# A change to a kernel

A Trainium2 kernel in raw Bass. Each change is traced through the code before it is run; then its result is given, and at the end why.

## The inputs

From the reference program:

~~~python
D_MODEL = 1024
BATCH = 1
SEQ = 256
DEPTH = 2
N_MIXERS = 2
N_RET = (DEPTH + 1) // 2
N_LRU = DEPTH // 2
RET_HEADS = D_MODEL // 256
RET_DK = 256
RET_DV = 2 * RET_DK
RET_QK_W = RET_HEADS * RET_DK
RET_V_W = RET_HEADS * RET_DV
RET_CHUNK = 128
ROPE_BASE = 10000.0
LRU_WIDTH = 1536
LRU_BLOCK = 256
LRU_BLOCKS = LRU_WIDTH // LRU_BLOCK
LRU_CONV = 4
LRU_C = 8.0
D_FF = ((8 * D_MODEL // 3 + 255) // 256) * 256
NORM_EPS = 1e-6
DEPTH_2 = 1
GRID_W = 64
CTX_LEN = 256
D_SSD = D_MODEL
SSD_HEADDIM = 64
SSD_HEADS = D_SSD // SSD_HEADDIM
SSD_GROUPS = 4
SSD_HEADS_PER_GROUP = SSD_HEADS // SSD_GROUPS
SSD_STATE = 128
CONV_W = 5
CHUNK = 128
CONV_DIM = D_SSD + 2 * SSD_GROUPS * SSD_STATE
D_FOURIER = D_MODEL // 2
FOURIER_GROUPS = 4
FOURIER_CH = D_FOURIER // FOURIER_GROUPS
D_MIX = D_SSD + D_FOURIER
D_PROJ = D_SSD + CONV_DIM + 2 * SSD_HEADS + D_FOURIER
N_EXPERT_GROUPS = 4
EXPERTS_PER_GROUP = 8
N_EXPERTS = N_EXPERT_GROUPS * EXPERTS_PER_GROUP
TOP_K_INNER = 2
def setup_inputs(seed=0):
    out = dict(first_inputs(seed))
    for name, value in second_inputs(seed + 1).items():
        if name != "x":
            out[name + "_2"] = value
    return out
def setup_inputs(seed=0):
    import zlib
    import numpy as np
    out = dict(_drawn_inputs(seed))
    spreads = {}
    factors = {'lru_gate_b': 14.461,
     'ctx_2': 4.232,
     'norm1_2': 2.885,
     'conv_b_2': 8.0,
     'd_skip_2': 200.0,
     'ssd_norm_2': 3.546,
     'b_rg_2': 21.957,
     'b_re_2': 18.345,
     'norm2_2': 3.251}
    for name, (base, spread) in spreads.items():
        noise = np.random.default_rng([zlib.crc32(name.encode()), seed]).standard_normal(out[name].shape)
        drawn = base * np.exp(spread * noise) if base else spread * noise
        out[name] = jnp.asarray(drawn.astype(out[name].dtype))
    for name, factor in factors.items():
        out[name] = (out[name] * factor).astype(out[name].dtype)
    return out
~~~

## The kernel

This version passes the check below. Parts that the changes do not touch are left out, as marked.

~~~python
from contextlib import ExitStack
import numpy as np
import concourse.bass as bass
from concourse import mybir
F32 = mybir.dt.float32
F32R = mybir.dt.float32r
I32 = mybir.dt.int32
ALU = mybir.AluOpType
ACT = mybir.ActivationFunctionType
AX_X = mybir.AxisListType.X
P = 128
T = 256
D = 1024
KD = D // P
EPS = 1e-6
HEADS, DK, DV = 4, 256, 512
KV = HEADS * DV // P
LW = 1536
KL = LW // P
LCONV = 4
LPAD = LCONV - 1
FF = 2816
KF = FF // P
SH, SP_, SG_, SN = 16, 64, 4, 128
KX, KB = D // P, SG_ * SN // P
# ... lines 26 to 33 left out
UNIT = 4096
BPU = UNIT // P
BPC = 8
# ... lines 37 to 39 left out
ROT = 6
STAT, MODB = 6, 7
# ... lines 42 to 47 left out
VOFF, _n = {}, 0
# ... lines 49 to 57 left out
UNIT_AT, _n = {}, 0
# ... lines 59 to 62 left out
DENSE = _n
CHUNK_AT, _n = {}, 0
for _name, _blocks_of in (("ret_g", KV * KD), ("ret_v", KV * KD), ("ffn_in0", 2 * KF * KD), ("ffn_out0", KF * KD),
# ... lines 66 to 71 stand in the diff
BODY = 12
TILE, _seq = {}, []
# ... lines 74 to 87 left out
_tiles("ret_out", 4)
_mod(1, 2)
_tiles("ffn_in0", 2 * KF // 2)
_tiles("ffn_out0", 4)
_mod(3, 4)
_tiles("lru_u", KL // 2)
_tiles("lru_y", KL // 2)
_tiles("lru_gate", KL)
_mod(5, 6, 7)
_tiles("lru_out", 4)
_mod(8, 9)
_tiles("ffn_in1", 2 * KF // 2)
_tiles("ffn_out1", 4)
# ... lines 101 to 130 left out
_tiles("dft", 3 * FG)
# ... lines 132 to 134 left out
for _n, _item in enumerate(_seq):
    TILE[_item] = _n
def two_blocks(nc, a, out):
    ctx = ExitStack()
    with ctx:
        def sb(name, shape, dt=F32):
# ... lines 141 to 145 left out
        def sem(name):
            return ctx.enter_context(nc.semaphore(name))
        ps = ctx.enter_context(nc.psum_tensor("ps", [P, 8, 512], F32))
        base = {}
        ring = [sb(f"ring{s}", [P, UNIT]) for s in range(RING)]
        X = sb("X", [P, KD, T])
        ones = sb("ones", [P, P])
# ... lines 153 to 156 left out
        cst = sb("cst", [P, 2560])
        lnb = sb("lnb", [P, T])
        rstd = sb("rstd", [P, T])
# ... lines 160 to 162 left out
        act2 = sb("act2", [P, 2, 512])
# ... lines 164 to 167 left out
        HM = sb("HM", [P, 2 * KD, T])
        SQ = sb("SQ", [P, KD, T])
        work = sb("work", [P, 13888])
        H, M = HM[:, 0:KD, :], HM[:, KD:2 * KD, :]
# ... lines 172 to 174 left out
        def cut(v, *dims):
            if len(dims) == 1:
                return v
            if len(dims) == 2:
                return v.rearrange("p (a b) -> p a b", b=dims[1])
            return v.rearrange("p (a b c) -> p a b c", b=dims[1], c=dims[2])
        def at(off, *dims, of=None):
            return cut((work if of is None else of)[:, off:off + int(np.prod(dims))], *dims)
        def col(name, i=0, n=1, rows=P):
            return vec[0:rows, VOFF[name][0] + i:VOFF[name][0] + i + n]
# ... lines 185 to 189 left out
        omv = at(48, 8, 2, of=small)
        osd, ors = small[:, 64:72], small[:, 72:80]
        rcos, rsin = cst[:, 0:512], cst[:, 512:1024]
# ... lines 193 to 199 stand in the diff
        ret_lo = [over("work", off, f"ret_lo{n}", CHUNK) for n, off in enumerate((1024, 3072, 12288))]
        RET_CHUNKS = CHUNK_AT["ffn_in0"][0]
        def part_hi(n):
# ... lines 203 to 208 stand in the diff
        sp8, nsp8 = small[:, 96:96 + KL], small[:, 108:108 + KL]
        lsp = at(120, 3, KL, of=small)
# ... lines 211 to 248 left out
        bank_full = [sem(f"bank_full{i}") for i in range(ROT)]
        bank_read = [sem(f"bank_read{i}") for i in range(ROT)]
# ... lines 251 to 257 stand in the diff
            "m_ready", "even_head", "y_ready", "exp_arg", "exp_ready", "msk_ready", "route_ready", "moe_init",
            "eq_ready", "sel_ready", "gath_full", "xg_ready", "sc_full", "sc_free", "gu_full", "gs_ready",
            "hs_ready", "ht_full", "ht_ready", "y_full", "yp_ready", "out_done", "dve_step", "act_step")}
        def bank(t):
            return ps[:, t % ROT, :]
        def await_room(pe, t):
            if t >= ROT:
                pe.wait_ge(bank_read[t % ROT], t // ROT)
        def await_full(eng, t):
            eng.wait_ge(bank_full[t % ROT], t // ROT + 1)
        def await_read(eng, t):
            eng.wait_ge(bank_read[t % ROT], t // ROT + 1)
        def chunks_by(name, j):
# ... lines 271 to 286 stand in the diff
            sp.dma_start(vec[:, :], a["vec"]).then_inc(s["ld_vec"], 16)
            sp.dma_start(X[:, :, :], a["x"]).then_inc(s["ld_x"], 16)
            for u in range(DENSE):
                if u >= RING:
                    sp.wait_ge(slot_used[u % RING], u // RING)
                sp.dma_start(ring[u % RING][:, :], a["dense"][u]).then_inc(slot_full[u % RING], 16)
            def expert_round(r):
                with sp.Fori(0, EXPERT_UNITS // BODY) as b:
                    for j in range(BODY):
                        u = DENSE + j
                        sp.wait_ge(slot_used[u % RING], b * (BODY // RING) + r * (EXPERT_UNITS // RING) + u // RING)
# ... lines 298 to 300 left out
            sp.wait_ge(s["route_ready"], 1)
            n_rounds = sp.value_load(rounds[0:1, 0:1], min_val=1, max_val=T // CAP)
# ... lines 303 to 309 stand in the diff
        def _(pool):
            pool.dma_start(cst[:, :], a["ret_cst"]).then_inc(s["ld_ret"], 16)
            pool.dma_start(iota[:, :], a["glob"][:, 0:CAP]).then_inc(s["ld_glob"], 16)
# ... lines 313 to 318 stand in the diff
            pool.wait_ge(s["tok6_ready"], 1)
            pool.dma_start(wfour, a["wfour"]).then_inc(s["ld_wfour"], 16)
            pool.wait_ge(s["y_ready"], KX)
            pool.dma_start(wroute, a["wroute"]).then_inc(s["ld_route"], 16)
        @block.tensor
        def _(pe):
            left = []
            def weights(name, i):
                u = UNIT_AT[name, i]
                pe.wait_ge(slot_full[u % RING], 16 * (u // RING + 1))
                if 0 < u < DENSE - 1:
                    left.append(slot_used[(u - 1) % RING])
                return ring[u % RING]
            def mm(o, l, r, start, stop, inc=None):
                i = pe.matmul(o, l, r, start=start, stop=stop)
                if left:
                    assert inc is None
                    i.then_inc(left.pop(), 1)
                elif inc is not None:
                    i.then_inc(inc, 1)
            def gemm(name, tile, mtiles, ktiles, src, ready=None, cols=T, per=2, first_block=0, first_tile=0):
                for m in range(mtiles):
                    t = TILE[tile, first_tile + m // per]
                    if m % per == 0:
                        await_room(pe, t)
                    for c in range(ktiles):
# ... lines 345 to 347 left out
                        if m == 0 and ready is not None:
                            ready(c)
                        last = c == ktiles - 1 and (m % per == per - 1 or m == mtiles - 1)
                        mm(bank(t)[:, (m % per) * cols:(m % per + 1) * cols], gemm.w[:, (b % BPU) * P:(b % BPU + 1) * P],
# ... lines 352 to 359 stand in the diff
                    for c in range(ktiles):
                        b = m * ktiles + c
                        if b % BPU == 0:
# ... lines 363 to 371 stand in the diff
                        o = bank(t)[:, (m % 2) * T:(m % 2 + 1) * T]
                        mm(o, wh, hi[:, c, :], c == 0, False)
# ... lines 374 to 379 stand in the diff
                    pe.wait_ge(s["csil_ready"], 1)
                t = TILE["mod", i]
                await_room(pe, t)
                strips = P // STRIP
                for c in range(KD):
                    rows = slice(c % strips * STRIP, (c % strips + 1) * STRIP)
                    mm(bank(t)[rows, :], csil[:, c, :], w[:, c * 512:(c + 1) * 512], c < strips, c >= KD - strips,
                       bank_full[t % ROT] if c == KD - 1 else None)
            def mod_cols(i):
                await_read(pe, TILE["mod", i])
                for m in range(4):
                    n = 2 * (4 * i + m)
                    mm(ps[:, MODB, n:n + 2], act2[:, i % 2, m * P:(m + 1) * P], col("fold", 0, 2), True, True,
                       s["mod_full"] if m == 3 else None)
            def norm_sums(squares):
                for j in range(4):
                    squares(j)
                    for c in (2 * j, 2 * j + 1):
                        mm(ps[:, STAT, 0:T], ones[:, :], SQ[:, c, :], c == 0, c == KD - 1,
# ... lines 399 to 406 stand in the diff
                i.then_inc(bank_full[t % ROT], 1)
            pe.wait_ge(s["ones_set"], 1)
            norm_sums(squares_of_input(0))
            split_gemm("ret_g", KV, KD, in_hi, in_lo, input_split(0), tile="g")
            for h in range(HEADS):
                t = TILE["v", 2 * h]
                await_room(pe, t)
                await_room(pe, t + 1)
                for c in range(KD):
                    if c == 0:
# ... lines 417 to 430 stand in the diff
                t = TILE[f"s{h}", 0]
                await_room(pe, t)
                pe.wait_ge(s["rope_done"], 4 + h + 1)
# ... lines 434 to 438 left out
            def values(h):
# ... lines 440 to 442 left out
                await_room(pe, t0)
                mm(bank(t0), sT[:, h % 2, 0:P], v[:, 0, h * DV:(h + 1) * DV], True, True, bank_full[t0 % ROT])
                await_room(pe, t1)
                mm(bank(t1), sT[:, h % 2, P:T], v[:, 0, h * DV:(h + 1) * DV], True, False)
                mm(bank(t1), sT[:, h % 2, T:T + P], v[:, 1, h * DV:(h + 1) * DV], False, True, bank_full[t1 % ROT])
            def turn_head(h):
                for tau in range(2):
                    t = TILE[f"t{h}", tau]
                    await_room(pe, t)
# ... lines 452 to 458 left out
            for tau in range(2):
# ... lines 460 to 485 stand in the diff
                pe.wait_ge(s["uc_ready"], 2 * n + 2)
                for gate in range(2):
                    t = TILE["lru_gate", 2 * n + gate]
                    await_room(pe, t)
# ... lines 490 to 496 left out
            mod_cols(5)
            mod_rows(7)
# ... lines 499 to 512 stand in the diff
            mod_cols(11)
            norm_sums(squares_of_input(4))
            norm_sums(squares_of_input(5))
            def turn(m):
                pe.wait_ge(s["wt_ready"], m + 1)
                t = TILE["turn", m]
                await_room(pe, t)
                blocks = [wctx[:, m % 2, 0:P], wctx[:, m % 2, P:T]]
                if m < KX:
                    blocks += [xs_lat[:, m, 0:P], xs_lat[:, m, P:T]]
                turned(t, blocks)
# ... lines 524 to 530 stand in the diff
            t = TILE["ssd_dt", 0]
            await_room(pe, t)
# ... lines 533 to 544 left out
            await_room(pe, t)
# ... lines 546 to 549 left out
            i.then_inc(bank_full[t % ROT], 1)
            pe.wait_ge(s["xw_ready"], 4)
            await_read(pe, TILE["turn", KX + KB - 1])
            await_read(pe, TILE["turn", KX + KB - 2])
# ... lines 554 to 562 left out
            for kind, i in head_order():
# ... lines 564 to 576 left out
                else:
# ... lines 578 to 588 left out
                    lo = (i % 4) * SP_
# ... lines 590 to 596 left out
            def fourier(g):
                t = TILE["dft", 3 * g]
                await_room(pe, t)
# ... lines 600 to 605 left out
                await_room(pe, t + 1)
                await_read(pe, t)
                for n, (tau, part, tab) in enumerate(((0, 0, clx), (1, 0, clx), (0, 1, slx), (1, 1, slx))):
                    lo = tau * 256 + part * P
                    mm(bank(t + 1)[:, 0:T], zz[:, g % 2, lo:lo + P], tab[:, tau, :], n == 0, n == 3,
                       bank_full[(t + 1) % ROT] if n == 3 else None)
                await_room(pe, t + 2)
# ... lines 613 to 615 left out
            norm_sums(squares_of_input(6))
# ... lines 617 to 626 stand in the diff
                    tt = TILE["t_tok", 2 * tau + half]
                    await_room(pe, tt)
                    turned(tt, [H[:, 4 * half + c, tau * P:(tau + 1) * P] for c in range(4)])
            await_room(pe, t)
# ... lines 631 to 635 left out
            await_room(pe, t)
# ... lines 637 to 708 left out
        def _(act):
            steps = [0]
            def fn(o, i, f, inc=None, **kw):
                x = act.activation(o, i, f, **kw)
                if inc is not None:
                    x.then_inc(inc, 1)
                return x
            def settle(x):
                x.then_inc(s["act_step"], 1)
                steps[0] += 1
                act.wait_ge(s["act_step"], steps[0])
            def read(t, o, f=ACT.Copy, cols=512, **kw):
                await_full(act, t)
                fn(o, bank(t)[:, 0:cols], f, bank_read[t % ROT], **kw)
            def pairs(v, j):
                return v[:, 2 * j:2 * j + 2, :].rearrange("p a b -> p (a b)")
            def squares(src, ready):
                for j in range(4):
                    ready(j)
                    fn(pairs(SQ, j), pairs(src, j), ACT.Square, s["sq_ready"])
            def inv_rms(n):
                act.wait_ge(s["stats_full"], n + 1)
                if n and n != 9:
                    await_norm(act, n - 1)
                settle(fn(lnb[:, :], ps[:, STAT, 0:T], ACT.Ln, scale=1.0 / D, bias=col("eps")))
                fn(rstd_of(n), lnb[:, :], ACT.Exp, s["rstd_ready"], scale=-0.5)
            def modulated(k, dst, gain, shift):
# ... lines 736 to 741 stand in the diff
                read(TILE["mod", i], act2[:, i % 2, :])
            def mixer_out(name, before=None):
                for j in range(4):
                    t = TILE[name, j]
# ... lines 746 to 755 stand in the diff
                    u, lo = CHUNK_UNIT[n]
                    act.wait_ge(slot_full[u % RING], 16 * (u // RING + 1))
                    if n >= SPLIT:
                        act.wait_ge(s["chunk_used"], n - SPLIT + 1)
                    fn(part_hi(n)[:, :], ring[u % RING][:, lo:lo + CHUNK], ACT.Copy, s["w_hi_ready"])
                chunk[0] = max(chunk[0], upto)
            def input_hi(i):
                for c in range(KD):
                    act.wait_ge(s["h_ready"], KD * i + c + 1)
                    fn(in_hi[:, c, :], H[:, c, :], ACT.Copy, s["in_hi_ready"])
                act.wait_ge(s["in_lo_ready"], KD * (i + 1))
# ... lines 767 to 785 left out
            for j in range(2 * HEADS):
                act.wait_ge(s["omv_ready"], j + 1)
# ... lines 788 to 830 stand in the diff
                    await_full(act, t)
# ... lines 832 to 837 left out
            for n in range(3):
                mod_read(5 + n)
                for i in range(4 * n, 4 * n + 4):
                    if i == 0:
                        await_read(act, TILE["lru_gate", KL - 1])
                        await_read(act, TILE["lru_gate", KL - 2])
                    fn(la[:, i, :], r_tiles(i)[:, 0, :], ACT.Exp, s["a_ready"] if i % 4 == 3 else None,
                       scale=nsp8[:, i:i + 1])
            for n in range(3):
                act.wait_ge(s["a_ready"], n + 1)
                for i in range(4 * n, 4 * n + 4):
                    fn(r_tiles(i)[:, 0, :], r_tiles(i)[:, 0, :], ACT.Tanh, s["th_ready"] if i % 4 == 3 else None,
                       scale=sp8[:, i:i + 1])
            for n in range(3):
# ... lines 852 to 868 stand in the diff
            squares(ctxT, lambda j: None)
            inv_rms(8)
# ... lines 871 to 875 left out
            def padded(m):
                t = TILE["ssd_in", m]
                await_full(act, t)
# ... lines 879 to 890 left out
            def turned_tile(m):
                t = TILE["turn", m]
                await_full(act, t)
# ... lines 894 to 984 left out
        def _(dve):
            steps = [0]
            def settle(x):
                x.then_inc(s["dve_step"], 1)
                steps[0] += 1
                dve.wait_ge(s["dve_step"], steps[0])
            def tt(o, x, y, op, inc=None):
                i = dve.tensor_tensor(out=o, in0=x, in1=y, op=op)
                if inc is not None:
                    i.then_inc(inc, 1)
                return i
# ... lines 996 to 1000 left out
            def stt(o, x, sc, y, op0, op1, inc=None):
                i = dve.scalar_tensor_tensor(out=o, in0=x, scalar=sc, in1=y, op0=op0, op1=op1)
                if inc is not None:
                    i.then_inc(inc, 1)
                return i
            MUL, ADD, SUB, MAX, EQ = ALU.mult, ALU.add, ALU.subtract, ALU.max, ALU.is_equal
# ... lines 1007 to 1016 left out
            def weights_lo(upto):
                for n in range(chunk[0], upto):
                    u, lo = CHUNK_UNIT[n]
                    dve.wait_ge(s["w_hi_ready"], n + 1)
                    tt(part_lo(n)[:, :], ring[u % RING][:, lo:lo + CHUNK], part_hi(n)[:, :].bitcast(F32), SUB,
                       s["w_lo_ready"])
                chunk[0] = max(chunk[0], upto)
            def normed(n, src, dst, gain=None):
                dve.wait_ge(s["rstd_ready"], n + 1)
                for c in range(KD):
                    if gain is None:
# ... lines 1028 to 1041 stand in the diff
                for c in range(KD):
                    dve.wait_ge(s["in_hi_ready"], KD * i + c + 1)
                    tt(in_lo[:, c, :], H[:, c, :], in_hi[:, c, :].bitcast(F32), SUB, s["in_lo_ready"])
            dve.memset(ones[:, :], 1.0).then_inc(s["ones_set"], 1)
# ... lines 1046 to 1073 left out
            def decayed(h):
                t = TILE[f"s{h}", 0]
                await_full(dve, t)
                tt(sT[:, h % 2, :], bank(t)[:, 0:384], decay[:, h, :], MUL, bank_read[t % ROT])
            def head_norm(h):
                for tau in range(2):
                    j, t = 2 * h + tau, TILE[f"o{h}", tau]
                    await_full(dve, t)
# ... lines 1082 to 1088 left out
            def gated(h):
                for tau in range(2):
                    t = TILE[f"t{h}", tau]
                    await_full(dve, t)
# ... lines 1093 to 1095 left out
                    g4 = sg[:, 4 * h:4 * h + 4, tau * P:(tau + 1) * P]
                    tt(g4, g4, cut(bank(t), 4, P), MUL, bank_read[t % ROT])
# ... lines 1098 to 1129 stand in the diff
                    x = stt(uc[:, i, :], upad[:, i, kk:kk + T], wk[kk], uc[:, i, :], MUL, ADD,
                            s["uc_ready"] if kk == LCONV - 1 else None)
# ... lines 1132 to 1135 left out
            await_read(dve, TILE["lru_gate", KL - 1])
            dve.wait_ge(s["uc_ready"], KL)
# ... lines 1138 to 1145 left out
            for n in range(3):
                dve.wait_ge(s["lsq_ready"], n + 1)
                settle(tt(four(li, n), four(li, n), four(uc, n), MUL))
                for i in range(4 * n, 4 * n + 4):
# ... lines 1150 to 1163 stand in the diff
            for n, (chunk, which, gain) in enumerate(((1, 1, "norm1"), (1, 0, "norm1"), (4, 0, "norm2"))):
                i = stt(coef[:, n, :], mod[:, chunk * KD:(chunk + 1) * KD, which], 1.0, col(gain, 0, KD), ADD, MUL)
# ... lines 1166 to 1171 left out
            def conv(m):
                lo = 0 if m < KX + KB else 1
# ... lines 1174 to 1361 left out
            def scatter_add(use0, n0):
                for part in range(4):
                    dve.wait_ge(s["sc_full"], use0 + (n0 + part + 1))
                    m2 = macc[:, 2 * part:2 * part + 2, :]
                    tt(m2, m2, cut(ps[:, 6 + (n0 + part) % 2, :], 2, T), ADD, s["sc_free"])
            def select(lo, par, count):
# ... lines 1368 to 1370 left out
                dve.wait_ge(s["eq_ready"], count)
                tt(cut(SGb[:, par, :], 4, CAP), cut(S2[:, par, :], 4, CAP), gc, MUL, s["sel_ready"])
            select(0, 0, 1)
            with dve.Fori(0, n_rounds) as r:
                with dve.Fori(0, EXPERT_UNITS // BODY) as b:
                    turns = r * (EXPERT_UNITS // BODY) + b
                    for par in range(2):
# ... lines 1378 to 1384 left out
                        dve.tensor_copy(SGt[:, par, :], ps[:, 6 + (5 * par + 4) % 2, 0:T]).then_inc(s["sc_free"], 1)
# ... lines 1386 to 1388 left out
                dve.wait_ge(s["moe_init"], r + 2)
            scatter_add(n_rounds * (5 * NE // 2), 0)
# ... lines 1391 to 1397 stand in the diff
    if n * UNIT != x.shape[1]:
        x = np.concatenate([x, np.zeros((P, n * UNIT - x.shape[1]), x.dtype)], 1)
    return x.reshape(P, n, UNIT).transpose(1, 0, 2)
def _blocks(w, tiles=None):
    kt, mt = w.shape[0] // P, w.shape[1] // P
    x = w.reshape(kt, P, mt, P).transpose(1, 2, 0, 3)
# ... lines 1404 to 1409 stand in the diff
    return np.moveaxis(x.reshape(*x.shape[:-1], -1, P), -1, 0).reshape(P, -1)
def _constants():
# ... lines 1412 to 1440 left out
def _layout(i):
    one = {n: np.asarray(x) for n, x in i.items()}
    wr = one["ret_w_in"][0]
    lo = 2 * HEADS * DK
    hv = HEADS * DV
    ffn_order = [t for j in range(KF // 2) for t in (2 * j, 2 * j + 1, KF + 2 * j, KF + 2 * j + 1)]
# ... lines 1447 to 1457 left out
    parts = {
        "mod": np.concatenate([_units(_rows(one["w_mod_2"][0][:, i * 512:(i + 1) * 512]).reshape(P, -1)) for i in range(MODS)]),
# ... lines 1460 to 1472 stand in the diff
    for e in range(0, NE, 2):
        for name in ("w_eg_2", "w_eu_2", "w_ed_2"):
# ... lines 1475 to 1518 left out
~~~

## The check

Each version is built for the chip and then run in the instruction-level simulator with its race detector on. The run must end, and the outputs must be finite and agree with the reference within bounds. A version can fail by a data race, a semaphore race, a deadlock, NaN or inf, wrong values, a read of memory that it has not written, or a refusal by the build. The simulator fills memory that was never written with NaN and refuses most reads of bytes that still belong to an earlier tile.

## Change 1, to the kernel above

~~~diff
--- before.py
+++ after.py
@@ -66,6 +66,8 @@
                           ("lru_u", KL * KD), ("lru_y", KL * KD), ("ffn_in1", 2 * KF * KD), ("ffn_out1", KF * KD)):
     CHUNK_AT[_name] = _n, _blocks_of // BPC
     _n += _blocks_of // BPC
+CHUNKS = _n
+OUTER = ("ffn_in0", "lru_u", "ffn_in1")
 CHUNK_UNIT = [(UNIT_AT[_name, _i * BPC // BPU], _i * BPC % BPU * P) for _name, (_f, _c) in CHUNK_AT.items()
               for _i in range(_c)]
 EXPERT_UNITS = 3 * NE
@@ -193,7 +195,7 @@
         decay = at(1024, HEADS, 384, of=flat_cst)
         in_hi, in_lo = over("HM", KD * T, "in_hi", KD, T), over("SQ", 0, "in_lo", KD, T)
         hid_hi, hid_lo = over("work", 0, "hid_hi", KF, T), over("work", KF * T, "hid_lo", KF, T)
-        w_at = [("cst", 0), ("work", 2 * KF * T), ("HM", 0)]
+        w_at = [("cst", 0), ("HM", 0), ("work", 2 * KF * T)]
         w_hi = [over(of, off, f"w_hi{n}", CHUNK) for n, (of, off) in enumerate(w_at)]
         w_lo = [over(of, off + CHUNK, f"w_lo{n}", CHUNK) for n, (of, off) in enumerate(w_at)]
         ret_hi = [over(of, off, f"ret_hi{n}", CHUNK) for n, (of, off) in enumerate((("work", 0), ("work", 2048), ("act2", 0)))]
@@ -203,6 +205,7 @@
             return ret_hi[n % SPLIT] if n < RET_CHUNKS else w_hi[(n - RET_CHUNKS) % SPLIT]
         def part_lo(n):
             return ret_lo[n % SPLIT] if n < RET_CHUNKS else w_lo[(n - RET_CHUNKS) % SPLIT]
+        sq2, scaled_up = at(6180, KD, T), at(13312, 2, T)
         upad, uc, gy, li = at(0, KL, LPAD + T), at(3108, KL, T), at(6180, KL, T), at(9252, KL, T)
         la = at(0, KL, T)
         lr_tail = at(12324, KL - KD, T)
@@ -251,7 +254,7 @@
         s = {n: sem(n) for n in (
             "ld_x", "ld_vec", "ld_glob", "ld_ret", "ld_ssd", "ld_ctx", "ld_wdt", "ld_wfour", "ld_route",
             "ones_set", "csil_zero", "csil_ready", "w_hi_ready", "w_lo_ready", "chunk_used", "in_hi_ready", "in_lo_ready",
-            "sq_ready", "stats_full", "rstd_ready", "scaled_ready", "h_ready", "x_ready", "rope_done",
+            "sq_ready", "osq_ready", "sum_ready", "silu_ready", "hid_ready", "gy_ready", "pool_ready", "pool_step", "stats_full", "rstd_ready", "scaled_ready", "h_ready", "x_ready", "rope_done",
             "on_ready", "omv_ready", "osd_ready", "pads_zero", "uc_ready", "lsp_dve", "lsp_act", "a_ready",
             "th_ready", "lsq_arg", "lsq_ready", "go_ready", "mod_full", "mod_ready", "conv_ready", "wt_ready",
             "dt_dve", "dt_act", "dt_ready", "tok6_ready", "xw_ready", "ea_ready", "dec_ready",
@@ -271,16 +274,24 @@
             first, count = CHUNK_AT[name]
             if name == "ret_v":
                 return min(first + 4 * (j + 1) + 2, first + count)
-            blocks = 2 * (j + 1) * (KF if name.startswith("ffn_out") else KD)
-            upto = first + -(-blocks // BPC) + 2
-            return min(upto, first + count) if name.startswith("ffn_out") or name == "lru_y" else upto
+            if name.startswith("ffn_out"):
+                return min(first + -(-2 * (j + 1) * KF // BPC) + 2, CHUNKS)
+            if name in OUTER and j < 4:
+                return first + 10 + j // 2
+            upto = first + 2 * (j + 1) + 2
+            return min(upto, first + count) if name == "lru_y" else upto
         def rstd_of(n):
             return act2[:, 0, 0:T] if n == 9 else rstd[:, :]
-        NORMS = [("h", 0), ("x", 0), ("h", 1), ("x", 1), ("h", 2), ("x", 2), ("h", 3), ("x", 3), ("h", 4), ("h", 5),
-                 ("h", 6), ("h", 7), ("h", 8)]
+        NORMS = [("h", 0), ("x", 0), ("ffn", 0), ("x", 1), ("lru", 0), ("x", 2), ("ffn", 1), ("x", 3), ("h", 1), ("h", 2),
+                 ("h", 3), ("h", 4), ("h", 5)]
         def await_norm(eng, n):
             kind, i = NORMS[n]
-            eng.wait_ge(s["h_ready"] if kind == "h" else s["x_ready"], (KD if kind == "h" else 4) * (i + 1))
+            if kind == "ffn":
+                await_read(eng, TILE[f"ffn_in{i}", KF - 1])
+            elif kind == "lru":
+                eng.wait_ge(s["pool_ready"], KL)
+            else:
+                eng.wait_ge(s["h_ready"] if kind == "h" else s["x_ready"], KD * (i + 1))
         block = ctx.enter_context(nc.Block())
         @block.sync
         def _(sp):
@@ -303,7 +314,7 @@
             with sp.If(n_rounds > 1):
                 with sp.Fori(1, n_rounds) as r:
                     expert_round(r)
-            sp.wait_ge(s["h_ready"], KD * 9)
+            sp.wait_ge(s["h_ready"], KD * 6)
             sp.dma_start(out, H).then_inc(s["out_done"], 16)
             sp.wait_ge(s["out_done"], 16)
         @block.gpsimd
@@ -313,6 +324,27 @@
             pool.dma_start(ident[:, :], a["glob"][:, CAP:CAP + P]).then_inc(s["ld_glob"], 16)
             pool.dma_start(upper[:, :], a["glob"][:, CAP + P:CAP + 2 * P]).then_inc(s["ld_glob"], 16)
             pool.dma_start(wdt[:, :, :], a["wdt"]).then_inc(s["ld_wdt"], 16)
+            steps = [0]
+            def settle(x):
+                x.then_inc(s["pool_step"], 1)
+                steps[0] += 1
+                pool.wait_ge(s["pool_step"], steps[0])
+            def sum_squares(i):
+                for j in range(1, 4):
+                    pool.wait_ge(s["sq_ready"], 4 * i + j + 1)
+                    settle(pool.tensor_tensor(out=sq2[:, 0:2, :], in0=sq2[:, 0:2, :], in1=sq2[:, 2 * j:2 * j + 2, :],
+                                              op=ALU.add))
+                pool.tensor_tensor(out=sq2[:, 0, :], in0=sq2[:, 0, :], in1=sq2[:, 1, :], op=ALU.add).then_inc(
+                    s["sum_ready"], 1)
+            rstd2 = rstd[:, :].unsqueeze(1).to_broadcast([P, 2, T])
+            sum_squares(1)
+            sum_squares(2)
+            pool.wait_ge(s["rstd_ready"], 5)
+            for j in range(KL):
+                await_read(pool, TILE["lru_u", j] if j < KL // 2 else TILE["lru_y", j - KL // 2])
+                v = upad[:, 2 * j:2 * j + 2, LPAD:] if j < KL // 2 else gy[:, 2 * j - KL:2 * j - KL + 2, :]
+                pool.tensor_tensor(out=v, in0=v, in1=rstd2, op=ALU.mult).then_inc(s["pool_ready"], 1)
+            sum_squares(3)
             await_read(pool, TILE["ffn_out1", 3])
             pool.dma_start(cst[:, 0:2048], a["ssd_cst"]).then_inc(s["ld_ssd"], 16)
             pool.dma_start(ctxT, a["ctx"]).then_inc(s["ld_ctx"], 16)
@@ -352,8 +384,17 @@
                            src(c), c == 0, c == ktiles - 1, bank_full[t % ROT] if last else None)
             def input_split(i):
                 return lambda c: pe.wait_ge(s["in_lo_ready"], KD * i + c + 1)
-            def split_gemm(name, mtiles, ktiles, hi, lo, ready=None, tile=None):
-                for m in range(mtiles):
+            behind = [False]
+            def chunk_begin(n):
+                pe.wait_ge(s["w_lo_ready"], n + 1)
+                chunk_end()
+                behind[0] = True
+            def chunk_end():
+                if behind[0]:
+                    left.append(s["chunk_used"])
+                behind[0] = False
+            def split_gemm(name, mtiles, ktiles, hi, lo, ready=None, tile=None, first_m=0):
+                for m in range(first_m, mtiles):
                     t = TILE[tile or name, m // 2]
                     if m % 2 == 0:
                         await_room(pe, t)
@@ -363,9 +404,7 @@
                             weights(name, b // BPU)
                         n = CHUNK_AT[name][0] + b // BPC
                         if b % BPC == 0:
-                            pe.wait_ge(s["w_lo_ready"], n + 1)
-                            if n:
-                                left.append(s["chunk_used"])
+                            chunk_begin(n)
                         if m == 0 and ready is not None:
                             ready(c)
                         wh, wl = (w[:, b % BPC * P:(b % BPC + 1) * P] for w in (part_hi(n), part_lo(n)))
@@ -374,6 +413,24 @@
                         mm(o, wh, lo[:, c, :], False, False)
                         mm(o, wl, hi[:, c, :], False, c == ktiles - 1,
                            bank_full[t % ROT] if c == ktiles - 1 and m % 2 == 1 else None)
+            def outer_gemm(name, i, after):
+                for c in range(KD):
+                    n = CHUNK_AT[name][0] + c
+                    if c * BPC % BPU == 0:
+                        weights(name, c * BPC // BPU)
+                    chunk_begin(n)
+                    pe.wait_ge(s["in_lo_ready"], KD * i + c + 1)
+                    for m in range(BPC):
+                        t = TILE[name, m // 2]
+                        if c == 0 and m % 2 == 0:
+                            await_room(pe, t)
+                        wh, wl = (w[:, m * P:(m + 1) * P] for w in (part_hi(n), part_lo(n)))
+                        o = bank(t)[:, (m % 2) * T:(m % 2 + 1) * T]
+                        mm(o, wh, in_hi[:, c, :], c == 0 and m % 2 == 0, False)
+                        mm(o, wh, in_lo[:, c, :], False, False)
+                        mm(o, wl, in_hi[:, c, :], False, c == KD - 1,
+                           bank_full[t % ROT] if c == KD - 1 and m % 2 == 1 else None)
+                    after(c)
             def mod_rows(i):
                 w = weights("mod", i)
                 if i == 0:
@@ -399,8 +456,21 @@
                            s["stats_full"] if c == KD - 1 else None)
             def squares_of_input(i):
                 return lambda j: pe.wait_ge(s["sq_ready"], 4 * i + j + 1)
-            def squares_of_tiles(name):
-                return lambda j: await_read(pe, TILE[name, j])
+            def squares_of_output(i):
+                return lambda j: pe.wait_ge(s["osq_ready"], 4 * i + j + 1)
+            def next_input(i, name, units):
+                chunk_end()
+                norm_sums(squares_of_output(i))
+                for u in units:
+                    mod_rows(u)
+                def after(c):
+                    if c == 4:
+                        pe.wait_ge(s["sum_ready"], i + 1)
+                        mm(ps[:, STAT, 0:T], ones[:, :], sq2[:, 0, :], True, True, s["stats_full"])
+                    if c == 6:
+                        for u in units:
+                            mod_cols(u)
+                outer_gemm(name, i + 1, after)
             def turned(t, srcs, last=True):
                 for n, src in enumerate(srcs):
                     i = pe.transpose(bank(t)[:, n * P:(n + 1) * P], src, ident[:, :])
@@ -417,14 +487,14 @@
                         weights("ret_v", h)
                     n = CHUNK_AT["ret_v"][0] + 4 * h + c // 2
                     if c % 2 == 0:
-                        pe.wait_ge(s["w_lo_ready"], n + 1)
-                        left.append(s["chunk_used"])
+                        chunk_begin(n)
                     wh, wl = (w[:, c % 2 * 512:(c % 2 + 1) * 512] for w in (part_hi(n), part_lo(n)))
                     for tau in range(2):
                         xh, xl = (x[:, c, tau * P:(tau + 1) * P] for x in (in_hi, in_lo))
                         mm(bank(t + tau), xh, wh, c == 0, False)
                         mm(bank(t + tau), xl, wh, False, False)
                         mm(bank(t + tau), xh, wl, False, c == KD - 1, bank_full[(t + tau) % ROT] if c == KD - 1 else None)
+            chunk_end()
             gemm("ret_q", "q", 8, KD, lambda c: H[:, c, :])
             gemm("ret_k", "k", 8, KD, lambda c: H[:, c, :])
             def scores(h):
@@ -460,26 +530,16 @@
                 for h in range(HEADS):
                     await_read(pe, TILE[f"t{h}", tau])
             gemm("ret_out", "ret_out", KD, KV, lambda c: sg[:, c, :])
-            norm_sums(squares_of_tiles("ret_out"))
-            mod_rows(1)
-            mod_rows(2)
-            mod_cols(1)
-            mod_cols(2)
-            norm_sums(squares_of_input(1))
+            next_input(0, "ffn_in0", (1, 2))
             def ffn(layer):
-                split_gemm(f"ffn_in{layer}", 2 * KF, KD, in_hi, in_lo,
-                           input_split(2 * layer + 1))
+                split_gemm(f"ffn_in{layer}", 2 * KF, KD, in_hi, in_lo, first_m=BPC)
                 split_gemm(f"ffn_out{layer}", KD, KF, hid_hi, hid_lo,
-                           lambda c: await_read(pe, TILE[f"ffn_in{layer}", c // 2 * 2 + 1]))
+                           lambda c: pe.wait_ge(s["hid_ready"], KF // 2 * layer + c // 2 + 1))
             ffn(0)
-            norm_sums(squares_of_tiles("ffn_out0"))
-            mod_rows(3)
-            mod_rows(4)
-            mod_cols(3)
-            mod_cols(4)
-            norm_sums(squares_of_input(2))
-            split_gemm("lru_u", KL, KD, in_hi, in_lo, input_split(2))
+            next_input(1, "lru_u", (3, 4))
+            split_gemm("lru_u", KL, KD, in_hi, in_lo, first_m=BPC)
             split_gemm("lru_y", KL, KD, in_hi, in_lo)
+            chunk_end()
             for n in range(KL // 2):
                 if n % 3 == 0:
                     w = weights("lru_gate", n // 3)
@@ -499,14 +559,10 @@
             mod_cols(6)
             mod_cols(7)
             gemm("lru_out", "lru_out", KD, KL, lambda c: li[:, c, :], lambda c: pe.wait_ge(s["go_ready"], c // 4 + 1))
-            norm_sums(squares_of_tiles("lru_out"))
-            mod_rows(8)
-            mod_rows(9)
-            mod_cols(8)
-            mod_cols(9)
-            norm_sums(squares_of_input(3))
+            next_input(2, "ffn_in1", (8, 9))
             ffn(1)
-            norm_sums(squares_of_tiles("ffn_out1"))
+            chunk_end()
+            norm_sums(squares_of_output(3))
             mod_rows(10)
             mod_rows(11)
             mod_cols(10)
@@ -524,7 +580,7 @@
             for m in range(KX + KB):
                 name, i = ("ssd_xs", m) if m < KX else ("ssd_b", m - KX)
                 gemm(name, "ssd_in", 1, KD, lambda c: hcat[:, c, :],
-                     (lambda c: pe.wait_ge(s["h_ready"], KD * 5 + c + 1)) if m == 0 else None, cols=2 * T, per=1,
+                     (lambda c: pe.wait_ge(s["h_ready"], KD * 2 + c + 1)) if m == 0 else None, cols=2 * T, per=1,
                      first_block=i * KD, first_tile=m)
                 if m >= TURN_LAG:
                     turn(m - TURN_LAG)
@@ -617,10 +673,10 @@
             for g in range(1, FG):
                 fourier(g)
             gemm("mix_out", "mix_out", KD, KX + FG, lambda c: mix[:, c, :],
-                 lambda c: pe.wait_ge(s["h_ready"], KD * 6 + c + 1) if c < KX else await_read(pe, TILE["dft", 3 * (c - KX) + 2]))
+                 lambda c: pe.wait_ge(s["h_ready"], KD * 3 + c + 1) if c < KX else await_read(pe, TILE["dft", 3 * (c - KX) + 2]))
             norm_sums(squares_of_input(7))
             pe.wait_ge(s["ld_route"], 16)
-            pe.wait_ge(s["h_ready"], KD * 8)
+            pe.wait_ge(s["h_ready"], KD * 5)
             t = TILE["route", 0]
             for tau in range(2):
                 for half in range(2):
@@ -736,6 +792,19 @@
                 for c in range(KD):
                     act.wait_ge(s["scaled_ready"], KD * k + c + 1)
                     fn(dst(c), dst(c), ACT.Identity, s["h_ready"], scale=gain(c), bias=shift(c))
+            def next_input(i, name, units):
+                first = CHUNK_AT[name][0]
+                inv_rms(2 * i + 1)
+                for j in range(4):
+                    for c in (2 * j, 2 * j + 1):
+                        act.wait_ge(s["x_ready"], KD * i + c + 1)
+                        fn(in_hi[:, c, :], X[:, c, :], ACT.Identity, s["in_hi_ready"], scale=col("norm_g", (2 * i + 2) * KD + c))
+                    fn(pairs(sq2, j), pairs(X, j), ACT.Square, s["sq_ready"])
+                    weights_hi(first + j + 3)
+                for u in units:
+                    mod_read(u)
+                weights_hi(first + KD)
+                inv_rms(2 * i + 2)
             def mod_read(i):
                 if i >= 2:
                     act.wait_ge(s["mod_full"], i - 1)
@@ -746,10 +815,10 @@
                     if before is not None:
                         before(j)
                     await_full(act, t)
-                    fn(pairs(M, j), bank(t), ACT.Copy)
-                    fn(pairs(SQ, j), bank(t), ACT.Square, bank_read[t % ROT])
+                    fn(pairs(SQ, j), bank(t), ACT.Square, s["osq_ready"])
+                    fn(pairs(M, j), bank(t), ACT.Copy, bank_read[t % ROT])
             def x_after(i):
-                return lambda j: act.wait_ge(s["x_ready"], 4 * i + j + 1)
+                return lambda j: act.wait_ge(s["x_ready"], KD * i + 2 * j + 2)
             chunk = [0]
             def weights_hi(upto):
                 for n in range(chunk[0], upto):
@@ -788,43 +857,32 @@
                 fn(osd[:, j:j + 1], omv[:, j, 1:2], ACT.Sqrt, s["osd_ready"], bias=col("eps"))
             act.wait_ge(s["chunk_used"], RET_CHUNKS - 2)
             mod_read(0)
+            weights_hi(CHUNK_AT["ffn_in0"][0] + 2)
             mixer_out("ret_out")
-            inv_rms(1)
-            mod_read(1)
-            mod_read(2)
-            squares(X, x_after(0))
-            weights_hi(CHUNK_AT["ffn_in0"][0] + 2)
-            inv_rms(2)
-            def ffn(layer, i):
-                input_hi(i)
+            next_input(0, "ffn_in0", (1, 2))
+            def ffn(layer):
                 for j in range(KF // 2):
-                    tg, tu = TILE[f"ffn_in{layer}", 2 * j], TILE[f"ffn_in{layer}", 2 * j + 1]
                     weights_hi(chunks_by(f"ffn_in{layer}", 2 * j))
-                    if j == 0:
-                        act.wait_ge(s["mod_full"], 3 if layer == 0 else 10)
-                    if j >= 2:
-                        await_read(act, tu - 4)
-                    read(tg, act2[:, j % 2, :], ACT.Silu)
+                    await_read(act, TILE[f"ffn_in{layer}", 2 * j])
+                    fn(act2[:, j % 2, :], act2[:, j % 2, :], ACT.Silu, s["silu_ready"])
                 mixer_out(f"ffn_out{layer}", lambda j: weights_hi(chunks_by(f"ffn_out{layer}", j)))
-            ffn(0, 1)
-            inv_rms(3)
-            await_read(act, TILE["ffn_in0", KF - 1])
-            await_read(act, TILE["ffn_in0", KF - 3])
-            mod_read(3)
-            mod_read(4)
-            squares(X, x_after(1))
-            weights_hi(CHUNK_AT["lru_u"][0] + 2)
-            inv_rms(4)
-            input_hi(2)
+            ffn(0)
+            next_input(1, "lru_u", (3, 4))
             act.wait_ge(s["pads_zero"], 1)
             for j in range(KL // 2):
                 t = TILE["lru_u", j]
                 weights_hi(chunks_by("lru_u", j))
                 await_full(act, t)
                 fn(upad[:, 2 * j:2 * j + 2, LPAD:], cut(bank(t), 2, T), ACT.Copy, bank_read[t % ROT])
+            def gelu(j):
+                act.wait_ge(s["pool_ready"], KL // 2 + j + 1)
+                fn(pairs(gy, j), pairs(gy, j), ACT.Gelu_apprx_tanh, s["gy_ready"])
             for j in range(KL // 2):
                 weights_hi(chunks_by("lru_y", j))
-                read(TILE["lru_y", j], pairs(gy, j), ACT.Gelu_apprx_tanh)
+                read(TILE["lru_y", j], pairs(gy, j))
+                if j:
+                    gelu(j - 1)
+            gelu(KL // 2 - 1)
             for n in range(KL // 2):
                 for gate in range(2):
                     t = TILE["lru_gate", 2 * n + gate]
@@ -852,17 +910,11 @@
                 act.wait_ge(s["lsq_arg"], n + 1)
                 u4 = uc[:, 4 * n:4 * n + 4, :].rearrange("p a b -> p (a b)")
                 fn(u4, u4, ACT.Sqrt, s["lsq_ready"])
+            weights_hi(CHUNK_AT["ffn_in1"][0] + 2)
             mixer_out("lru_out")
-            inv_rms(5)
-            mod_read(8)
-            mod_read(9)
-            squares(X, x_after(2))
-            weights_hi(CHUNK_AT["ffn_in1"][0] + 2)
-            inv_rms(6)
-            ffn(1, 3)
+            next_input(2, "ffn_in1", (8, 9))
+            ffn(1)
             inv_rms(7)
-            await_read(act, TILE["ffn_in1", KF - 1])
-            await_read(act, TILE["ffn_in1", KF - 3])
             mod_read(10)
             mod_read(11)
             act.wait_ge(s["ld_ctx"], 16)
@@ -1028,14 +1080,26 @@
                         tt(dst(c), src(c), rstd_of(n), MUL, s["scaled_ready"])
                     else:
                         stt(dst(c), src(c), gain(c), rstd_of(n), MUL, MUL, s["h_ready"])
-            def add_normed(n, gain):
-                dve.wait_ge(s["rstd_ready"], n + 1)
+            rstd2 = rstd[:, :].unsqueeze(1).to_broadcast([P, 2, T])
+            def scaled_output(j):
+                m2 = M[:, 2 * j:2 * j + 2, :]
+                settle(tt(m2, m2, rstd2, MUL))
+            def residual(i, j):
+                for c in (2 * j, 2 * j + 1):
+                    stt(X[:, c, :], M[:, c, :], gain_of(2 * i + 1)(c), X[:, c, :], MUL, ADD, s["x_ready"])
+            def next_input(i, name):
+                first, gain = CHUNK_AT[name][0], gain_of(2 * i + 2)
+                dve.wait_ge(s["rstd_ready"], 2 * i + 2)
+                scaled_output(0)
                 for j in range(4):
+                    residual(i, j)
+                    if j < 3:
+                        scaled_output(j + 1)
                     for c in (2 * j, 2 * j + 1):
-                        i = stt(M[:, c, :], M[:, c, :], gain(c), rstd[:, :], MUL, MUL)
-                    settle(i)
-                    x2 = X[:, 2 * j:2 * j + 2, :]
-                    tt(x2, x2, M[:, 2 * j:2 * j + 2, :], ADD, s["x_ready"])
+                        dve.wait_ge(s["in_hi_ready"], KD * (i + 1) + c + 1)
+                        stt(in_lo[:, c, :], X[:, c, :], gain(c), in_hi[:, c, :].bitcast(F32), MUL, SUB, s["in_lo_ready"])
+                    if j:
+                        weights_lo(first + 3 * j - j // 3)
             def gain_of(i):
                 return lambda c: col("norm_g", i * KD + c)
             def input_lo(i):
@@ -1098,32 +1162,34 @@
             for step, h in ((decayed, 0), (decayed, 1), (head_norm, 0), (decayed, 2), (head_norm, 1), (gated, 0),
                             (decayed, 3), (head_norm, 2), (gated, 1), (head_norm, 3), (gated, 2), (gated, 3)):
                 step(h)
-            add_normed(1, gain_of(1))
             weights_lo(CHUNK_AT["ffn_in0"][0] + 2)
-            normed(2, lambda c: X[:, c, :], lambda c: H[:, c, :], gain_of(2))
+            next_input(0, "ffn_in0")
             def ffn(layer):
-                input_lo(2 * layer + 1)
                 for j in range(KF // 2):
                     tg, tu = TILE[f"ffn_in{layer}", 2 * j], TILE[f"ffn_in{layer}", 2 * j + 1]
+                    hid, hi = cut(act2[:, j % 2, :], 2, T), hid_hi[:, 2 * j:2 * j + 2, :]
+                    weights_lo(chunks_by(f"ffn_in{layer}", 2 * j))
+                    if j == 0:
+                        dve.wait_ge(s["mod_full"], 3 if layer == 0 else 10)
+                        dve.wait_ge(s["rstd_ready"], 4 * layer + 3)
+                    await_full(dve, tg)
+                    tt(hid, cut(bank(tg), 2, T), rstd2, MUL, bank_read[tg % ROT])
                     weights_lo(chunks_by(f"ffn_in{layer}", 2 * j + 1))
-                    await_read(dve, tg)
                     await_full(dve, tu)
-                    hid, hi = cut(act2[:, j % 2, :], 2, T), hid_hi[:, 2 * j:2 * j + 2, :]
-                    settle(tt(hid, hid, cut(bank(tu), 2, T), MUL))
+                    tt(scaled_up, cut(bank(tu), 2, T), rstd2, MUL, bank_read[tu % ROT])
+                    await_read(dve, tu)
+                    dve.wait_ge(s["silu_ready"], KF // 2 * layer + j + 1)
+                    settle(tt(hid, hid, scaled_up, MUL))
                     settle(dve.tensor_copy(hi, hid))
-                    tt(hid_lo[:, 2 * j:2 * j + 2, :], hid, hi.bitcast(F32), SUB, bank_read[tu % ROT])
-                first, count = CHUNK_AT[f"ffn_out{layer}"]
-                weights_lo(first + count)
+                    tt(hid_lo[:, 2 * j:2 * j + 2, :], hid, hi.bitcast(F32), SUB, s["hid_ready"])
+                weights_lo(chunks_by(f"ffn_out{layer}", 3))
             ffn(0)
-            add_normed(3, gain_of(3))
-            weights_lo(CHUNK_AT["lru_u"][0] + 2)
-            normed(4, lambda c: X[:, c, :], lambda c: H[:, c, :], gain_of(4))
-            input_lo(2)
-            await_full(dve, TILE["ffn_out0", 3])
+            next_input(1, "lru_u")
             dve.memset(upad[:, :, 0:LPAD], 0.0).then_inc(s["pads_zero"], 1)
+            first, count = CHUNK_AT["lru_u"][0], CHUNK_AT["lru_u"][1] + CHUNK_AT["lru_y"][1]
             for i in range(KL):
-                weights_lo(chunks_by("lru_u" if i < KL // 2 else "lru_y", i % (KL // 2)))
-                await_read(dve, TILE["lru_u", i // 2])
+                weights_lo(first + min(count, 10 + (5 * i + 4) // 4))
+                dve.wait_ge(s["pool_ready"], i // 2 + 1)
                 wk = [col("lconv_w", kk * KL + i) for kk in range(LCONV)]
                 settle(ts(uc[:, i, :], upad[:, i, 0:T], wk[0], MUL, col("lconv_b", i), ADD))
                 for kk in range(1, LCONV):
@@ -1150,14 +1216,15 @@
                     x = dve.tensor_tensor_scan(uc[:, i, :], la[:, i, :], li[:, i, :], 0.0, MUL, ADD)
                 settle(x)
                 if n == 0:
-                    for j in range(KL // 2):
-                        await_read(dve, TILE["lru_y", j])
+                    dve.wait_ge(s["gy_ready"], KL // 2)
                 tt(four(li, n), four(uc, n), four(gy, n), MUL, s["go_ready"])
-            add_normed(5, gain_of(5))
             weights_lo(CHUNK_AT["ffn_in1"][0] + 2)
-            normed(6, lambda c: X[:, c, :], lambda c: H[:, c, :], gain_of(6))
+            next_input(2, "ffn_in1")
             ffn(1)
-            add_normed(7, gain_of(7))
+            dve.wait_ge(s["rstd_ready"], 8)
+            for j in range(4):
+                scaled_output(j)
+                residual(3, j)
             dve.wait_ge(s["mod_full"], 12)
             bm = col("b_mod", 0, 6 * KD).unsqueeze(2).to_broadcast([P, 6 * KD, 2])
             settle(tt(mod[:, :, :], ps[:, MODB, 0:12 * KD].rearrange("p (a b) -> p a b", b=2), bm, ADD))
@@ -1391,7 +1458,7 @@
             dve.wait_ge(s["sc_free"], n_rounds * (5 * NE // 2) + 6)
             for c in range(KD):
                 stt(X[:, c, :], macc[:, c, :], mod[:, 5 * KD + c, 0:1], X[:, c, :], MUL, ADD,
-                    s["x_ready"] if c % 2 == 1 else None)
+                    s["x_ready"])
             normed(12, lambda c: X[:, c, :], lambda c: H[:, c, :], lambda c: col("final", c))
 def _units(x):
     n = -(-x.shape[1] // UNIT)
@@ -1404,6 +1471,13 @@
     if tiles is not None:
         x = x[:, tiles]
     return _units(x.reshape(P, -1))
+def _outer_blocks(w, tiles=None):
+    kt, mt = w.shape[0] // P, w.shape[1] // P
+    x = w.reshape(kt, P, mt, P).transpose(1, 2, 0, 3)
+    if tiles is not None:
+        x = x[:, tiles]
+    first = x[:, :BPC].transpose(0, 2, 1, 3)
+    return _units(np.concatenate([first.reshape(P, -1), x[:, BPC:].reshape(P, -1)], 1))
 def _rows(w):
     return w.reshape(-1, P, w.shape[1]).transpose(1, 0, 2)
 def _cols(x):
@@ -1460,13 +1534,13 @@
         "ret_q": _blocks(wr[:, 0:D]), "ret_k": _blocks(wr[:, D:lo]), "ret_g": _blocks(wr[:, lo + hv:]),
         "ret_v": np.concatenate([_units(_rows(wr[:, lo + h * DV:lo + (h + 1) * DV]).reshape(P, -1)) for h in range(HEADS)]),
         "ret_out": _blocks(one["ret_w_out"][0]),
-        "lru_y": _blocks(one["lru_w_in"][0][:, 0:LW]), "lru_u": _blocks(one["lru_w_in"][0][:, LW:]),
+        "lru_y": _blocks(one["lru_w_in"][0][:, 0:LW]), "lru_u": _outer_blocks(one["lru_w_in"][0][:, LW:]),
         "lru_gate": np.concatenate(gate_units), "lru_out": _blocks(one["lru_w_out"][0]),
         "ssd_xs": _blocks(wi[:, x0:b0]), "ssd_b": _blocks(wi[:, b0:c0]), "ssd_c": _blocks(wi[:, c0:t0]),
         "ssd_z": _blocks(wi[:, z0:x0]), "ssd_f": _blocks(wi[:, f0:]), "mix_out": _blocks(one["w_out_2"][0]),
     }
     for layer in range(2):
-        parts[f"ffn_in{layer}"] = _blocks(one["ffn_w_in"][layer], ffn_order)
+        parts[f"ffn_in{layer}"] = _outer_blocks(one["ffn_w_in"][layer], ffn_order)
         parts[f"ffn_out{layer}"] = _blocks(one["ffn_w_out"][layer])
     dense = np.concatenate([parts[name][first:first + n] for name, first, n in STREAM])
     experts = []
~~~

### Trace

1. Hunks in order.
- Constants: `CHUNKS`, `OUTER`. `w_at` swaps slots 1 and 2 (cst, H, work).
- New views `sq2` (work 6180..8228) and `scaled_up` (work 13312..13824).
- Semaphores added: `osq_ready`, `sum_ready`, `silu_ready`, `hid_ready`, `gy_ready`, `pool_ready`, `pool_step`.
- `chunks_by`, `NORMS`, `await_norm`: new counts. sync: final `h_ready` is now KD*6.
- gpsimd: sums of squares in `sq2`, scaling of `upad` and `gy` by `rstd`.
- PE: `chunk_begin`/`chunk_end`, `outer_gemm`, `squares_of_output`, `next_input`, `hid_ready` waits, renumbered `h_ready`.
- ACT: `next_input`, SQ before M in `mixer_out`, Silu in `act2`, Gelu in `gy`, earlier `weights_hi`.
- DVE: `scaled_output`, `residual`, `next_input`, new `ffn`, conv pacing, `x_ready` per column.
- Host: `_outer_blocks` for `ffn_in*` and `lru_u`.

2. Space. `work` is 13888 wide. The hidden halves take 2*22*256 = 11264, the weight pair 2*1024 reaches 13312, and `scaled_up` ends at 13824. No allocation grows. Closed.

3. Does slot 1 in H destroy live data? ACT reaches `weights_hi(CHUNK_AT["ffn_in0"][0] + 2)` after the `omv_ready` loop for all heads and after `mod_read(0)`. The `ret_q` and `ret_k` readers of H come before the scores those head outputs depend on. H is free of the printed projections. The weight halves fill HM 0..2048; M and `in_hi` start at 2048. Disjoint.

4. `in_hi` lies over M. Is M[c] read before `in_hi[:, c, :]` replaces it? `residual` reads M[c] and increments `x_ready`; ACT waits `x_ready >= KD*i + c + 1` before that column. `scaled_output(j + 1)` touches only the next pair, whose own `x_ready` is still to come. `in_lo` lies over SQ, and DVE first waits `rstd_ready >= 2*i + 2`, behind the PE sums over SQ. Closed by those two waits.

5. Chunk accounting. `chunk_end()` after `ret_v` queues the last `chunk_used`, and the second `mm` after it posts it. `weights_hi` needs `chunk_used >= n - SPLIT + 1`. The three-entry `w_at` and the old `act.wait_ge(s["chunk_used"], RET_CHUNKS - 2)` agree with SPLIT = 3. With F = RET_CHUNKS, the chunks F and F+1 need F-2 and F-1 uses, both available. The `left` list may hold two entries, but the first `mm` calls of these loops carry no `inc`.

6. The early `weights_hi` also waits for the first `ffn_in0` unit in the ring, before ACT reads the `ret_out` tiles. `RING` and `STREAM` are left out, so ring progress there cannot be settled. With four slots and the order `ret_out`, mod 1, mod 2, `ffn_in0`, it needs `ret_out` unit 2 released, which the start of unit 3 does without ACT. It is not counted as a fault.

7. Banks around `outer_gemm`. Mod 1 and mod 2 plus input tiles 0..3 make six tiles for ROT = 6. The four input tiles follow the four `ret_out` tiles by six places, and ACT has read those before the outer product can begin. `mod_cols` at c == 6 waits for mod reads that ACT issues after its j loop. No shortage of banks appears by itself.

8. ACT `next_input(0)`, each trip in issue order:
- j=0: waits `x_ready` 1 and 2, writes `in_hi` 0,1, squares, then `weights_hi(F+3)`.
- j=1: waits 3 and 4, then `weights_hi(F+4)`.
- j=2: waits 5 and 6, then `weights_hi(F+5)`.
- j=3: waits 7 and 8, then `weights_hi(F+6)`.

`w_hi_ready` gains one per chunk, so it stands at F+5 when trip 2 ends. The call on entry had reached only F+2.

9. DVE `next_input(0)`, in issue order:
- Before the loop: `scaled_output(0)`.
- j=0: `residual(0,0)` brings `x_ready` to 2, then pair 1 is scaled and `in_lo` 0,1 written.
- j=1: `residual` brings 4, pair 2 is scaled, `in_lo` 2,3, then `weights_lo(F+3)`.
- j=2: `residual` brings 6, pair 3 is scaled, `in_lo` 4,5, then `weights_lo(first + 3 * j - j // 3)` = `weights_lo(F+6)`.
- j=3: only here does `residual(0,3)` bring `x_ready` to 7 and 8.

10. Can PE keep the first trips moving? Chunk F needs `w_lo_ready` F+1 and `in_lo_ready` 1, both supplied. Beginning F+1 posts use of F, which admits ACT's chunk F+3. Beginning F+2 needs `w_lo_ready` F+3, supplied at DVE j=1, and posts use of F+1, which admits F+4. Thus ACT finishes trip 2 with `w_hi_ready` = F+5.

11. Does DVE's trip 2 then finish? `weights_lo(F+6)` runs n = F+3, F+4, F+5. The last executes `dve.wait_ge(s["w_hi_ready"], n + 1)`, that is F+6. ACT produces that count only after `act.wait_ge(s["x_ready"], KD * i + c + 1)` with c = 6 and 7, values 7 and 8. `x_ready` stands at 6, and the next increments are in DVE's j=3 trip, behind the blocked wait. ACT waits for DVE at 7; DVE waits for ACT at F+6.

12. Could another increment break the cycle? `w_hi_ready` is raised only by ACT's `weights_hi` in the printed lines, and ACT is stopped. The other printed `x_ready` writer is a later DVE instruction. Nothing printed supplies either count. PE can consume through chunk F+4 using `in_lo_ready` 5, but chunk F+5 lacks its low part. Pool waits for the fourth square. Nor did an earlier call run ahead: chunk F+5 lies beyond every earlier bound, since ret_v's is capped by `min(first + 4 * (j + 1) + 2, first + count)`. The cycle holds on every schedule.

13. Remaining places. `await_read(dve, tu)` follows its own instruction's increment and closes. `sq2` overlaps `hid_lo` from j=1, but DVE's `rstd_ready` 3 follows the PE read of `sq2`. `_outer_blocks` puts the first eight output blocks k-major, matching `outer_gemm`. Pool's operands are all SBUF, as the Trainium skill's PSUM page requires of that engine. These are not reached before step 11, or are sound.

14. Weighing. The ring question in step 6 is open but would also end in a hang. The certain fault is the cycle in the first `next_input`: `weights_lo` asks at j=2 for a high part that ACT makes only after the fourth pair of X. The forecast is a deadlock before `ffn_in0` completes.

Verdict before the run: it deadlocks (chance of passing: 3 in 100).

### Result

The version deadlocked.

~~~text
DeadlockException: Deadlock detected!
simulate(): machine quiescent with 24 timeline(s) still parked — deadlock:
  core 0 I-117: parked on SemWait { wait: SyncWait { sync_type: semaphore, id: 108, ant_name: Some("slot_used2"), wait_mode: sem_ge_imm, wait_value: Some(4), wait_reg: None }, receive_overhead_ns: 0 }
  core 0 I-1768: parked on SemWait { wait: SyncWait { sync_type: semaphore, id: 143, ant_name: Some("sum_ready"), wait_mode: sem_ge_imm, wait_value: Some(1), wait_reg: None }, receive_overhead_ns: 29 }
  core 0 I-494: parked on SemWait { wait: SyncWait { sync_type: semaphore, id: 141, ant_name: Some("sq_ready"), wait_mode: sem_ge_imm, wait_value: Some(8), wait_reg: None }, receive_overhead_ns: 35 }
  core 0 I-7425: parked on SemWait { wait: SyncWait { sync_type: semaphore, id: 153, ant_name: Some("x_ready"), wait_mode: sem_ge_imm, wait_value: Some(7), wait_reg: None }, receive_overhead_ns: 8 }
[cut]
~~~

## Why change 1 failed

Another version passed the same check. Against the failing version:

~~~diff
--- before.py
+++ after.py
@@ -428,7 +428,7 @@
                         o = bank(t)[:, (m % 2) * T:(m % 2 + 1) * T]
                         mm(o, wh, in_hi[:, c, :], c == 0 and m % 2 == 0, False)
                         mm(o, wh, in_lo[:, c, :], False, False)
-                        mm(o, wl, in_hi[:, c, :], False, c == KD - 1,
+                        mm(o, wl, in_hi[:, c, :], False, c == KD - 1 and m % 2 == 1,
                            bank_full[t % ROT] if c == KD - 1 and m % 2 == 1 else None)
                     after(c)
             def mod_rows(i):
@@ -1099,7 +1099,7 @@
                         dve.wait_ge(s["in_hi_ready"], KD * (i + 1) + c + 1)
                         stt(in_lo[:, c, :], X[:, c, :], gain(c), in_hi[:, c, :].bitcast(F32), MUL, SUB, s["in_lo_ready"])
                     if j:
-                        weights_lo(first + 3 * j - j // 3)
+                        weights_lo(first + (0, 3, 5, KD)[j])
             def gain_of(i):
                 return lambda c: col("norm_g", i * KD + c)
             def input_lo(i):
~~~

The first `next_input` contains a circular wait. Write F for `CHUNK_AT["ffn_in0"][0]`. At j=2, DVE runs `weights_lo(first + 3 * j - j // 3)`, which is F+6. Its last chunk, F+5, executes `dve.wait_ge(s["w_hi_ready"], n + 1)` for F+6.

ACT's trips j=0..2 end with `weights_hi(first + j + 3)` at F+5. The high part of chunk F+5 comes only in ACT's j=3 trip, after waits on `x_ready` for 7 and 8. DVE's `residual(0, 3)` would raise those, but it stands behind the blocked wait.

The message shows `x_ready` parked at 7. The other three lines follow from it. Sync waits on `slot_used2` for a ring slot that the stopped PE would release. Pool waits for the fourth square, `sq_ready` 8. PE stops after c == 4 on `sum_ready` 1, which Pool cannot give. DVE's own wait is probably in the cut part, so its line is likely rather than shown.

The repair makes the bound `first + (0, 3, 5, KD)[j]`. At j=2 DVE then asks for F+5, which ACT supplies in its own j=2 trip, before its wait for 7, and the rest moves to j=3. This cures the cycle. The other changed line alters only the stop flag of the last matmul for each even `m` in `outer_gemm`; it adds or removes no wait or increment, so it has no part in the cycle.

The deciding rule comes from the code: an engine's later instructions cannot supply what its own blocked wait needs. The same semaphore waits on a chip would hang there too (not run).

The trace in hindsight. The forecast was right and reached the real cause; step 11 decided it, and `x_ready` 7 confirms it. Two readings are false. Step 10's "`in_lo_ready` 1" and step 12's "`in_lo_ready` 5" omit the base: `outer_gemm(name, i + 1, after)` makes the waits 8+0+1 = 9 and 8+4+1 = 13. Step 12 also stops PE because "chunk F+5 lacks its low part"; PE stops earlier, in `after(4)`, at `pe.wait_ge(s["sum_ready"], i + 1)`. Step 12's fourth square is right: `sq_ready` 8. Step 6 rested on left-out `RING` and `STREAM`. The result settles that doubt at this place, since ACT got past that early call.

To carry over. When weight preparation is split between two engines and interleaved with a residual exchange, tabulate per trip the count each engine requests beside the count the other has issued before its next wait on the first.
